# A change to a kernel

A Trainium2 kernel in Tile. Each change is traced through the code before it is run; then its result is given, and at the end why.

## The inputs

From the reference program:

~~~python
D_MODEL = 1024
BATCH = 1
SEQ = 1024
DEPTH = 1
HEAD_DIM = 64
Q_BLOCK = 128
RMS_EPS = 1e-6
NEG_INF = -1e30
FORCE_SCORE = 1e9
N_BUCKETS = 32
BUCKET_EXACT = 16
BUCKET_MAX_DIST = 2048
A_HEADS = 4
A_CMP_LEN = 32
A_CMP_STRIDE = 16
A_PHI_HIDDEN = 128
A_SEL_BLOCK = 64
A_SEL_TOPK = 16
A_WINDOW = 512
B_GROUPS = ((128, 1), (512, 4), (2048, 16))
B_HEADS_PER_GROUP = 2
B_HEADS = B_HEADS_PER_GROUP * len(B_GROUPS)
C_HEADS = 4
D_HEADS = 4
D_Q_LORA = 256
D_KV_LORA = 128
D_NOPE = 64
D_ROPE = 32
D_VDIM = 64
ROPE_THETA = 10000.0
D_FF = 2816
FFN_CONV_WIDTH = 3
N_BRANCHES = 4
IN_SPLITS = (
    A_HEADS * HEAD_DIM,
    6 * HEAD_DIM,
    3 * A_HEADS,
    3 * B_HEADS * HEAD_DIM,
    3 * C_HEADS * HEAD_DIM,
    C_HEADS,
    D_Q_LORA,
    D_KV_LORA,
    D_ROPE,
)
D_IN = sum(IN_SPLITS)
A_OUT = A_HEADS * HEAD_DIM
B_OUT = B_HEADS_PER_GROUP * HEAD_DIM
C_OUT = C_HEADS * HEAD_DIM
D_OUT = D_HEADS * D_VDIM
kernel_name = 'hybrid_nsa_dilated_fox_mla_block'
~~~

The reference program's inputs, by name, type and shape:

~~~text
x: float32 [1, 1024, 1024]
rel_bias_table: float32 [32, 10]
norm_attn_pre: float32 [1, 1024]
norm_attn_post: float32 [1, 1024]
norm_ffn_pre: float32 [1, 1024]
norm_ffn_post: float32 [1, 1024]
w_in: float32 [1, 1024, 2992]
nsa_cmp_pos: float32 [1, 32, 64]
nsa_phi_k_w1: float32 [1, 2048, 128]
nsa_phi_k_w2: float32 [1, 128, 64]
nsa_phi_v_w1: float32 [1, 2048, 128]
nsa_phi_v_w2: float32 [1, 128, 64]
fox_forget_bias: float32 [1, 4]
mla_q_norm: float32 [1, 256]
mla_kv_norm: float32 [1, 128]
mla_w_uq: float32 [1, 256, 384]
mla_w_ukv: float32 [1, 128, 512]
w_branch_a: float32 [1, 256, 1024]
w_branch_b: float32 [1, 128, 1024]
w_branch_c: float32 [1, 256, 1024]
w_branch_d: float32 [1, 256, 1024]
w_merge_gate: float32 [1, 4, 1024, 1024]
w_o: float32 [1, 1024, 1024]
ffn_w_up: float32 [1, 1024, 5632]
ffn_conv_w: float32 [1, 3, 5632]
ffn_conv_b: float32 [1, 5632]
ffn_w_down: float32 [1, 2816, 1024]
~~~

## The kernel

This version passes the check below. Parts that the changes do not touch are left out, as marked.

~~~python
import math
from contextlib import ExitStack
import numpy as np
import concourse.bass as bass
from concourse import mybir
F32 = mybir.dt.float32
F32R = mybir.dt.float32r
BF16 = mybir.dt.bfloat16
AF = mybir.ActivationFunctionType
ALU = mybir.AluOpType
PSUM = bass.MemoryType.PSUM
DRAM = bass.MemoryType.DRAM
D = 1024
S = 1024
KT = 8
FF = 2816
NJ = FF // 128
EPS = 1e-6
NEG = -1e30
CLAMP = 1e20
# ... lines 21 to 26 stand in the diff
RLEN = 1920
def _buckets(dist):
    dist = np.maximum(dist, 0)
    d = np.maximum(dist, 1).astype(np.float64)
    large = 16 + np.floor(np.log(d / 16) / math.log(2048 / 16) * 16).astype(np.int64)
    return np.where(dist < 16, dist, np.minimum(large, 31))
def shape_constants():
    c = {}
    i = np.arange(RLEN)
    dist = np.where(i < 1280, 1023 - i, np.where(i < 1792, 4 * (255 - (i - 1280)), 16 * (63 - (i - 1792))))
    onehot = np.zeros((32, RLEN), np.float32)
    onehot[_buckets(dist), i] = 1.0
    c["onehot"] = onehot
    ok = np.zeros((ROWS, RLEN), bool)
# ... lines 41 to 45 left out
    inv = (np.float32(10000.0) ** (-np.arange(0, 32, 2, dtype=np.float32) / np.float32(32))).astype(np.float32)
    ang = np.arange(S, dtype=np.float32)[:, None] * inv[None, :]
    tm = lambda v: v.astype(np.float32).reshape(8, 128, 16).transpose(1, 0, 2)
    c["rot"] = np.ascontiguousarray(np.stack([tm(np.cos(ang)), tm(np.sin(ang))], 1))
    t = np.arange(S)
    cc = np.arange(64)
    okc = (16 * cc[None, :] + 31 <= t[:, None]) & (cc[None, :] < 63)
    c["cmpmask"] = np.ascontiguousarray(
        np.where(okc, 0.0, NEG).astype(np.float32).reshape(8, 128, 64).transpose(1, 0, 2))
    p = np.arange(128)
    tri = (p[:, None] <= p[None, :]).astype(np.float32)
    c["misc"] = np.concatenate([np.eye(128, dtype=np.float32), tri, np.ones((128, 128), np.float32)], 1)
# ... lines 58 to 64 left out
def body(tc, a, out):
    nc = tc.nc
    ctx = ExitStack()
    pool = lambda name, bufs=1, **kw: tc.tile_pool(name=name, bufs=bufs, **kw)
    A, V, G, T, SP = nc.scalar, nc.vector, nc.gpsimd, nc.tensor, nc.sync
    drp = ctx.enter_context(pool("drp", space=DRAM))
    rows_d = drp.tile([ROWS, RLEN], F32, name="rows_d")
    skew_d = [drp.tile([129 * 1281], F32, name=f"skew_d{i}") for i in range(6)]
# ... lines 73 to 88 stand in the diff
    ident, tri, ones = miscc[:, 0:128], miscc[:, 128:256], miscc[:, 256:384]
    def split_weights(hi, lo, raw, eng, scale):
        if scale == 1.0:
            A.copy(hi, raw)
            eng.tensor_tensor(lo, raw, hi.bitcast(F32), op=ALU.subtract)
        else:
            A.mul(hi, raw, scale)
            V.scalar_tensor_tensor(lo, raw, scale, hi.bitcast(F32), op0=ALU.mult, op1=ALU.subtract)
    def load_weights(src, shape, pool_=None, scale=1.0, eng=None):
        pool_ = pool_ or wp
        raw = wp.tile([128] + shape, F32, name="wraw", tag="wraw", bufs=2)
        SP.dma_start(raw, src)
        hi = pool_.tile([128] + shape, F32R, name="whi", tag="whi", bufs=2)
        lo = pool_.tile([128] + shape, F32R, name="wlo", tag="wlo", bufs=2)
        split_weights(hi, lo, raw, eng or V, scale)
        return hi, lo
    def gemm(ps, lhs, rhs, kts):
        n = len(kts)
        for ii, kt in enumerate(kts):
            lh, ll = lhs(kt)
            rh, rl = rhs(kt)
# ... lines 110 to 128 stand in the diff
        pss = c1.enter_context(pool("pss", bufs=2, space=PSUM))
        psf = c1.enter_context(pool("psf", bufs=1, space=PSUM))
        pst = c1.enter_context(pool("pst", bufs=2, space=PSUM))
        psv = c1.enter_context(pool("psv", bufs=1, space=PSUM))
        def bank(shape=(128, 512), dt=F32):
            return psd.tile(list(shape), dt, name="pd", tag="pd")
        def tile4(name, tag, shape=(128, S), dt=F32R):
            return ap.tile(list(shape), dt, name=name, tag=tag, bufs=BUFS[tag])
        def fill_tile(i):
            br, m = FILL[i]
            raw = ap.tile([128, KT, 128], F32, name="fraw", tag="fraw", bufs=1)
            SP.dma_start(raw, a["wg"][br, m])
            fh = ap.tile([128, KT, 128], F32R, name="fh", tag="fh", bufs=1)
            fl = ap.tile([128, KT, 128], F32R, name="fl", tag="fl", bufs=1)
            with tc.high_priority(offset=-LOW):
                split_weights(fh, fl, raw, G, 1.0)
                for hf in range(2):
                    ps = psf.tile([128, 512], F32, name="pf", tag="pf")
                    gemm(ps, lambda k: (fh[:, k], fl[:, k]), h_half(hf), range(KT))
                    t = ap.tile([128, 512], F32, name="ft", tag="ft", bufs=1)
                    A.activation(t, ps, AF.Tanh, scale=0.5)
                    A.dma_start(gate_d[i][:, 512 * hf:512 * hf + 512], t)
        fills = iter(range(len(FILL)))
        def fill():
# ... lines 153 to 193 stand in the diff
        for c in range(0, RLEN, 480):
            oh = ap.tile([32, 2, 480], F32, name="oh", tag="P", bufs=BUFS["P"])
            SP.dma_start(oh[:, 0], a["onehot"][:, c:c + 480])
            SP.dma_start(oh[0:ROWS, 1], a["rowmask"][:, c:c + 480])
            ps = bank()
            T.matmul(ps[0:ROWS, 0:480], tab, oh[:, 0], start=True, stop=True)
            rsb = ap.tile([ROWS, 480], F32, name="rsb", tag="P", bufs=BUFS["P"])
            V.tensor_tensor(rsb, ps[0:ROWS, 0:480], oh[0:ROWS, 1], op=ALU.add)
            A.dma_start(rows_d[:, c:c + 480], rsb)
        def skew(dst, row, c0, n, parts, pitch):
            A.dma_start(bass.AP(tensor=dst.tensor, offset=dst.offset, ap=[[pitch, parts], [1, n]]),
                         bass.AP(tensor=rows_d.tensor, offset=rows_d.offset + row * RLEN + c0, ap=[[0, parts], [1, n]]))
# ... lines 206 to 211 left out
        SP.dma_start(cmpmask, a["cmpmask"])
        dmf = ap.tile([128, 2, 384], F32, name="dmf", tag="bias", bufs=BUFS["bias"])
        SP.dma_start(dmf, a["diagmask"])
# ... lines 215 to 221 left out
        def toeplitz(row):
            t, src = bias_tile(), skew_d[row]
            SP.dma_start(t, bass.AP(tensor=src.tensor, offset=src.offset + 127, ap=[[1280, 128], [1, 1152]]))
            return t
        def project(src, scale=1.0):
            hi, lo = load_weights(src, [KT, 128], scale=scale, eng=G)
# ... lines 228 to 231 left out
        def cs(hf):
# ... lines 233 to 246 left out
        def q_pair(src, kind="n"):
            qs = [ap.tile([128, S], F32R, name="qs", tag="qs", bufs=BUFS["qs"]) for _ in range(2)]
# ... lines 249 to 252 left out
        def k_pair(src, kind="n", shared=False):
            ks = [ap.tile([128, S], F32R, name="ks", tag="ks", bufs=BUFS["ks"]) for _ in range(2)]
# ... lines 255 to 268 left out
        def v_pair(src, kind="n"):
            vt = ap.tile([128, S], F32, name="vt", tag="vt", bufs=BUFS["vt"])
            for hf, ps in project(src):
                A.copy(permuted(vt, hf, kind), psin(ps, kind))
            vs = ap.tile([128, 2, 8, 128], F32R, name="vs", tag="vs", bufs=BUFS["vs"])
            for hb in range(2):
                tp = pst.tile([128, 4, 2, 64], F32, name="vtp", tag="pt")
# ... lines 276 to 279 left out
                hi, lo = vs[:, :, 4 * hb:4 * hb + 4, 0:64], vs[:, :, 4 * hb:4 * hb + 4, 64:128]
# ... lines 281 to 283 left out
        def softmax_rows(chunks, clamp=BIG, stat=None, two=False):
            P = ap.tile([128, S], F32, name="P", tag="P", bufs=BUFS["P"])
            nm = ap.tile([128, 8], F32, name="nm", tag="nm", bufs=BUFS["nm"])
            prev, c0 = clamp, 0
            for i, (passes, n, bias) in enumerate(chunks):
                ps = pss.tile([128, 512], F32, name="ps", tag="ps")
# ... lines 290 to 296 left out
                V.tensor_tensor_reduce(P[:, c0:c0 + n], ps[:, 0:n], bias, -1.0, prev, ALU.add, ALU.min,
                                       accum_out=m)
# ... lines 299 to 303 left out
        def normalize(P, n, den, nm, gate=None, guard=False):
# ... lines 305 to 312 left out
        def pv(pvt, P2, blocks, first, last):
# ... lines 314 to 316 left out
            for bl in groups:
# ... lines 318 to 322 left out
                at = {x: i for i, x in enumerate(slots)}
                i0 = 1 if holes and at[holes[0]] == 0 else 0
                i1 = len(slots) - (1 if holes and i0 == 0 else 0)
                tp = pst.tile([128, 4, 128], F32, name="ptp", tag="pt")
# ... lines 327 to 329 left out
                th = ap.tile([128, 4, 128], F32R, name="th", tag="th", bufs=BUFS["th"])
                tl = ap.tile([128, 4, 128], F32R, name="tl", tag="tl", bufs=BUFS["tl"])
# ... lines 332 to 336 left out
                for b, (_, _, vs) in enumerate(bl):
# ... lines 338 to 345 left out
                    if la:
                        T.matmul(pvt, vs, ph, start=False, stop=True)
        def fold(dst, pvt, e):
            tmp = ap.tile([128, 256], F32, name="fo", tag="fo", bufs=BUFS["fo"])
            o_, s_ = slice(64 * e, 64 * e + 64), slice(64 - 64 * e, 128 - 64 * e)
            A.copy(tmp[o_], pvt[s_])
            V.tensor_tensor(dst, pvt[o_], tmp[o_], op=ALU.add)
        def new_pv():
            return psv.tile([128, 256], F32, name="pvt", tag="pv")
        def q_passes(qs, e, ks, kl, qb, k0, n):
            q = slice(128 * qb, 128 * qb + 128)
            r = slice(64 * e, 64 * e + 64)
            return [(qs[:, q], ks[:, k0:k0 + n], 0), (qs[r, q], kl[r, k0:k0 + n], 0)]
# ... lines 359 to 362 left out
            n1 = 256 if n - 256 <= 512 else 512
            return [(k0, n - n1), (k1 - n1, n1)]
        def causal_chunks(mk, qb, k0, k1, bias):
            o = 896 - 128 * qb
            return [(mk(qb, c, max(n, 256)), n, bias[:, o + c:o + c + n]) for c, n in cuts(k0, k1)]
        def causal_blocks(vs, k1):
            return [((128 * b, 128 * b), 128, vs[:, b]) for b in range(k1 - 1)] + [
                ((None, 128 * (k1 - 1)), 128, vs[:, k1 - 1])]
# ... lines 371 to 381 stand in the diff
            ss = ap.tile([128, 1], F32, name="lss", tag="lss", bufs=BUFS["lss"])
            A.activation(sq[:, 0:ncol], ps[:, c0:c0 + ncol], AF.Square, accum_out=ss)
            A.activation(ss, ss, AF.Sqrt, bias=epst[:, 0:1], scale=1.0 / dim)
            V.reciprocal(ss, ss)
            V.tensor_scalar(sq[:, 0:ncol], ps[:, c0:c0 + ncol], ss, None, op0=ALU.mult)
            bs = slice(128 * b, 128 * b + 128)
            tp = pst.tile([128, 2, 128], F32, name="ltp", tag="pt")
            for k in range(ncol // 128):
                T.transpose(tp[:, k], sq[:, 128 * k:128 * k + 128], ident)
                hi, lo = dst[k]
                g = latg[:, gcol + k:gcol + k + 1]
                A.activation(hi[:, bs], tp[:, k], AF.Copy, scale=g)
                V.scalar_tensor_tensor(lo[:, bs], tp[:, k], g, hi[:, bs].bitcast(F32), op0=ALU.mult, op1=ALU.subtract)
        latg = ap.tile([128, 3], F32, name="latg")
        SP.dma_start(latg, a["latg"])
        rot = ap.tile([128, 2, 8, 16], F32, name="rot")
        SP.dma_start(rot, a["rot"])
        def rotate(x, n):
            xv, (b0, nb, nh) = x, n
            c = rot[:, 0, b0:b0 + nb, None, :].to_broadcast([128, nb, nh, 16])
            s_ = rot[:, 1, b0:b0 + nb, None, :].to_broadcast([128, nb, nh, 16])
            x1, x2 = xv[:, :, :, 0:16], xv[:, :, :, 16:32]
            t = ap.tile([128, 4, 256], F32, name="rt", tag="P", bufs=BUFS["P"])
            tv = [t[:, i, 0:nb * nh * 16].rearrange("p (b h d) -> p b h d", b=nb, h=nh) for i in range(4)]
            V.tensor_tensor(tv[0], x1, c, op=ALU.mult)
            V.tensor_tensor(tv[1], x2, s_, op=ALU.mult)
            V.tensor_tensor(tv[2], x2, c, op=ALU.mult)
            V.tensor_tensor(tv[3], x1, s_, op=ALU.mult)
            V.tensor_tensor(x1, tv[0], tv[1], op=ALU.subtract)
# ... lines 411 to 422 stand in the diff
        V.tensor_scalar(gate, gate, 1.0, 0.5, op0=ALU.add, op1=ALU.mult)
        fb = ap.tile([128, 4], F32, name="fb")
        SP.dma_start(fb, a["fbias"])
        z = ap.tile([128, 8, 4], F32, name="z")
        V.tensor_tensor(z, sm[:, :, 44:48], fb[:, None, :].to_broadcast([128, 8, 4]), op=ALU.add)
        zn = ap.tile([128, 8, 4], F32, name="zn")
        A.activation(zn, z, AF.Abs)
        A.activation(zn, zn, AF.Exp, scale=-1.0)
        A.activation(zn, zn, AF.Ln, bias=1.0)
        V.tensor_scalar(z, z, 0.0, None, op0=ALU.min)
        V.tensor_tensor(z, z, zn, op=ALU.subtract)
        cum = ap.tile([128, 8, 4], F32, name="cum")
        zf = z.rearrange("p b h -> p (b h)")
        pt1 = pst.tile([128, 64], F32, name="cumps", tag="pt")
        T.matmul(pt1[:, 0:32], tri, zf, start=True, stop=True)
        T.matmul(pt1[:, 32:64], ones, zf, start=True, stop=True)
        tot = ap.tile([128, 8, 4], F32, name="tot")
        V.memset(tot[:, 0], 0.0)
        for b in range(1, 8):
            V.tensor_tensor(tot[:, b], pt1[:, 32 + 4 * b - 4:32 + 4 * b], tot[:, b - 1], op=ALU.add)
        V.tensor_tensor(cum.rearrange("p b h -> p (b h)"), pt1[:, 0:32], tot.rearrange("p b h -> p (b h)"), op=ALU.add)
# ... lines 444 to 447 left out
        for hf, ps in project(a["win"][0]):
# ... lines 449 to 456 left out
        w2 = ap.tile([128, 192], F32, name="w2")
# ... lines 458 to 470 left out
        V.tensor_tensor(u, hx, hx, op=ALU.mult)
        V.tensor_scalar(u, u, 0.044715, 1.0, op0=ALU.mult, op1=ALU.add)
        V.tensor_tensor(u, u, hx, op=ALU.mult)
        A.activation(u, u, AF.Tanh, scale=math.sqrt(2.0 / math.pi))
        V.scalar_tensor_tensor(u, u, 1.0, hx, op0=ALU.add, op1=ALU.mult)
        V.tensor_scalar(u, u, 0.5, None, op0=ALU.mult)
# ... lines 477 to 479 left out
        ps = bank()
# ... lines 481 to 483 left out
        ps = bank()
# ... lines 485 to 489 left out
        raw = wp.tile([128, 512], F32, name="wraw", tag="wraw", bufs=2)
# ... lines 491 to 501 left out
        for b in range(8):
            ps = bank((128, 256))
            bs = slice(128 * b, 128 * b + 128)
# ... lines 505 to 510 left out
        raw = wp.tile([128, 2, 384], F32, name="wraw", tag="wraw", bufs=2)
        SP.dma_start(raw, a["wuq"])
        A.copy(wq[0], raw)
        V.tensor_tensor(wq[1], raw, wq[0].bitcast(F32), op=ALU.subtract)
        qt = [tile4("qt", "kl" if i < 3 else "bias", (128, 2, 4, 96), F32) for i in range(4)]
        for b in range(8):
            ps = bank((128, 384))
            bs = slice(128 * b, 128 * b + 128)
# ... lines 519 to 528 left out
        for hb in range(2):
            tp = pst.tile([96, 512], F32, name="krp", tag="pt")
# ... lines 531 to 535 left out
        for pr in range(2):
            QD, KD = [], []
            for e in range(2):
                kd = [tile4("kd", "ks") for _ in range(2)]
                src = kn[pr][64 * e:64 * e + 64]
# ... lines 541 to 544 left out
                    tmp = tile4("kt", "P", (64, S), F32)
# ... lines 546 to 550 left out
                for hb in range(2):
                    tp = pst.tile([96, 512], F32, name="qtp", tag="pt")
# ... lines 553 to 559 left out
            ot = new_ot()
            for e in range(2):
# ... lines 562 to 565 left out
                for g in range(4):
                    pvt = new_pv()
                    P2 = []
                    for qb in (2 * g, 2 * g + 1):
                        P, n, den, nm = softmax_rows(causal_chunks(mk, qb, 0, 128 * qb + 128, causal))
# ... lines 571 to 575 left out
        ks, kl = k_pair(a["win"][1], shared=True)
        va = v_pair(a["win"][2])
        for pr in range(2):
            qs = q_pair(a["win"][3 + pr])
            ot = new_ot()
            for e in range(2):
# ... lines 582 to 584 left out
                for g in range(4):
# ... lines 586 to 588 left out
                    for qb in (2 * g, 2 * g + 1):
                        P, n, den, nm = softmax_rows(causal_chunks(mk, qb, 0, 128 * qb + 128, bias))
# ... lines 591 to 595 left out
                    for qb in (2 * g, 2 * g + 1):
# ... lines 597 to 599 left out
                        P, n, den, nm = softmax_rows(ch)
# ... lines 601 to 610 left out
                    for qb in (2 * g, 2 * g + 1):
                        P, n, den, nm = softmax_rows(
# ... lines 613 to 618 left out
        for pr in range(2):
            ks, kl = k_pair(a["win"][6 + 3 * pr])
            qs = q_pair(a["win"][5 + 3 * pr])
            vc = v_pair(a["win"][7 + 3 * pr])
            ot = new_ot()
            for e in range(2):
# ... lines 625 to 627 left out
                for hb in range(2):
                    tp = pst.tile([128, 4, 128], F32, name="ctp", tag="pt")
# ... lines 630 to 632 left out
                for g in range(4):
                    pvt = new_pv()
                    P2 = []
                    for qb in (2 * g, 2 * g + 1):
# ... lines 637 to 643 left out
                        P, n, den, nm = softmax_rows(ch)
# ... lines 645 to 651 left out
        ks, kl = k_pair(a["win"][12])
        qs = q_pair(a["win"][11])
        vb = v_pair(a["win"][13])
        ot0 = new_ot()
        for e in range(2):
            fill()
            bias = toeplitz(4 + e)
            for g in range(4):
# ... lines 660 to 662 left out
                for qb in (2 * g, 2 * g + 1):
                    P, n, den, nm = softmax_rows(causal_chunks(mk, qb, max(0, 128 * qb - 128), 128 * qb + 128, bias),
# ... lines 665 to 678 left out
        for e in range(2):
# ... lines 680 to 683 left out
            for s_ in range(4):
                p_, st = slice(64 * (s_ % 2), 64 * (s_ % 2) + 64), s_ // 2
# ... lines 686 to 689 left out
            for r4 in range(4):
                pvt = new_pv()
                P2 = []
                for st in range(2):
# ... lines 694 to 697 left out
                    P, n, den, nm = softmax_rows([(ps_, 512, bt[:, st])], stat=(st1[:, qb, e, 0:1], st1[:, qb, e, 1:2]),
# ... lines 699 to 703 left out
        for s_ in range(4):
            src = st1[64 * (s_ % 2):64 * (s_ % 2) + 64].rearrange("p (r t) e c -> p r t (e c)", r=4)
# ... lines 706 to 710 left out
        n0, d0, n1, d1 = st0[:, :, :, 0], st0[:, :, :, 1], st1n[:, :, :, 0], st1n[:, :, :, 1]
        mw = ap.tile([128, 4, 8, 2], F32, name="mw")
        V.tensor_tensor(mw[:, 0], n0, n1, op=ALU.min)
        V.tensor_tensor(mw[:, 1], mw[:, 0], n0, op=ALU.subtract)
        V.tensor_tensor(mw[:, 2], mw[:, 0], n1, op=ALU.subtract)
        A.activation(mw[:, 1:3], mw[:, 1:3], AF.Exp)
        V.tensor_tensor(mw[:, 0], mw[:, 1], d0, op=ALU.mult)
        V.tensor_tensor(mw[:, 3], mw[:, 2], d1, op=ALU.mult)
        V.tensor_tensor(mw[:, 0], mw[:, 0], mw[:, 3], op=ALU.add)
        V.reciprocal(mw[:, 0], mw[:, 0])
        V.tensor_tensor(mw[:, 1], mw[:, 1], mw[:, 0], op=ALU.mult)
        V.tensor_tensor(mw[:, 2], mw[:, 2], mw[:, 0], op=ALU.mult)
        wx = {}
        for i in (1, 2):
            wx[i] = tile4("wx", "P", (128, 8, 2, 64), F32)
            V.tensor_copy(wx[i], mw[:, i].unsqueeze(3).to_broadcast([128, 8, 2, 64]))
        for hb in range(2):
            for i in (1, 2):
                tp = pst.tile([128, 4, 128], F32, name="wtp", tag="pt")
                for b in range(4):
                    T.transpose(tp[:, b], wx[i][:, 4 * hb + b].rearrange("p e d -> p (e d)"), ident)
                tv = tp.rearrange("p b k -> p (b k)")
                if i == 1:
                    V.tensor_tensor(ot0[:, cs(hb)], ot0[:, cs(hb)], tv, op=ALU.mult)
                else:
                    V.tensor_tensor(permuted(ot1, hb, "u"), permuted(ot1, hb, "u"), psin(tv, "u"), op=ALU.mult)
# ... lines 737 to 745 stand in the diff
        for br, f0, nk in branches:
            for k in range(nk):
                raw = p2.tile([128, S], F32, name="oraw", tag="oraw", bufs=2)
                A.dma_start(raw, o_d[f0 + 128 * k:f0 + 128 * k + 128, :])
                oh = p2.tile([128, S], F32R, name=f"oh{br}{k}")
                ol = p2.tile([128, S], F32R, name=f"ol{br}{k}")
                split_weights(oh, ol, raw, V, 1.0)
                O[br, k] = oh, ol
        for m in range(KT):
            braw = p2.tile([128, 7, 128], F32, name="braw", tag="braw", bufs=1)
            SP.dma_start(braw, a["wbr"][m])
            bh = p2.tile([128, 7, 128], F32R, name="bh", tag="bh", bufs=1)
            bl = p2.tile([128, 7, 128], F32R, name="bl", tag="bl", bufs=1)
            split_weights(bh, bl, braw, V, 1.0)
            for bi, (br, f0, nk) in enumerate(branches):
                kt0 = f0 // 128
                early = (br, m) in FILL
                if not early:
                    gh, gl = load_weights(a["wg"][br, m], [KT, 128])
                for hf in range(2):
                    c = slice(512 * hf, 512 * hf + 512)
                    t = p2.tile([128, 512], F32, name="tg", tag="tg", bufs=4)
                    if early:
                        SP.dma_start(t, gate_d[FILL.index((br, m))][:, c])
                    else:
                        pg = psg.tile([128, 512], F32, name="pg", tag="pg")
                        gemm(pg, lambda k: (gh[:, k], gl[:, k]), h_half(hf), range(KT))
                        A.activation(t, pg, AF.Tanh, scale=0.5)
                    pb = psg.tile([128, 512], F32, name="pb", tag="pb")
# ... lines 775 to 846 stand in the diff
            def up(j, s, hf):
                if (j, s) not in wts:
# ... lines 849 to 857 stand in the diff
                if hf == 0:
                    cr = p4.tile([128, 2], F32, name="cr", tag="cr", bufs=8)
                    V.tensor_copy(cr, ps[:, 510:512])
                    carry[j, s] = cr
                else:
                    cr = carry[j, s]
                    V.scalar_tensor_tensor(o[:, 0:2], cr, w[:, 0:1], o[:, 0:2], op0=ALU.mult, op1=ALU.add)
                    V.scalar_tensor_tensor(o[:, 0:1], cr[:, 1:2], w[:, 1:2], o[:, 0:1], op0=ALU.mult, op1=ALU.add)
                conv[s] = o
                if s == 1:
                    A.activation(conv[0], conv[0], AF.Silu)
                    V.tensor_tensor(act[j][hf], conv[0], conv[1], op=ALU.mult)
            for js in [(0, 1)] + [(j,) for j in range(2, NJ)]:
                for hf in range(2):
# ... lines 872 to 928 stand in the diff
    pair = lambda base, p: rg((base + 128 * p, base + 128 * p + 128))
    tiles = [rg((256, 384)), rg((384, 448), (512, 576)), rg((448, 512), (576, 640)), pair(0, 0), pair(0, 1)]
    for p in range(2):
        tiles += [pair(1804, p), pair(2060, p), pair(2316, p)]
# ... lines 933 to 942 stand in the diff
    r["cpos"] = np.concatenate([pos, pos], 0)
    w1 = [f(n).reshape(32, 64, 128).transpose(1, 0, 2) for n in ("nsa_phi_k_w1", "nsa_phi_v_w1")]
    r["phi_w1"] = np.concatenate(w1, 0)
    r["phi_w2"] = np.concatenate([f("nsa_phi_k_w2"), f("nsa_phi_k_w2"), f("nsa_phi_v_w2")], 1)
    r["wuq"] = ktile(f("mla_w_uq"))
    ukv = f("mla_w_ukv").reshape(128, 4, 2, 64)
    r["wukv"] = np.concatenate([ukv[:, :, 0].reshape(128, 256), ukv[:, :, 1].reshape(128, 256)], 1)
    mt = lambda w: np.stack([ktile(w[:, 128 * m:128 * m + 128]) for m in range(w.shape[1] // 128)])
# ... lines 951 to 962 stand in the diff
    import concourse.bacc as bacc
    import concourse.tile as tile
    from concourse.bass_utils import run_bass_kernel_spmd
    nc = bacc.Bacc("TRN2", target_bir_lowering=False, num_devices=1, dynamic_dma_scratch_size=1024)
    arrays = layouts(inputs)
    aps = {k: nc.dram_tensor("in_" + k, v.shape, mybir.dt.from_np(v.dtype), kind="ExternalInput").ap()
           for k, v in arrays.items()}
    out = nc.dram_tensor("out_0", (D, S), F32, kind="ExternalOutput").ap()
# ... lines 971 to 974 stand in the diff
~~~

## The check

Each version is built for the chip and then run in the instruction-level simulator with its race detector on. The run must end, and the outputs must be finite and agree with the reference within bounds. A version can fail by a data race, a semaphore race, a deadlock, NaN or inf, wrong values, a read of memory that it has not written, or a refusal by the build. The simulator fills memory that was never written with NaN and refuses most reads of bytes that still belong to an earlier tile. Tile gives a tile its slot at its first write; tiles of one tag take their slots in the order in which the code first writes them, while other ready work may be reordered; a deadlock over slots is found when the kernel is built.

## Change 1, to the kernel above

~~~diff
--- before.py
+++ after.py
@@ -21,6 +21,7 @@
 BIG = 3.0e38
 ROWS = 10
 NFILL = 12
+TM = 432
 FILL = [(br, m) for br in (1, 2) for m in range(8)][:NFILL]
 LOW = 10 ** 6
 BUFS = dict(qs=4, ks=4, kl=3, vs=2, vt=1, P=4, th=2, tl=2, bias=2, ot=2, fo=2, nm=8, lsq=1, lss=4, y=8, hh=8)
@@ -73,16 +74,14 @@
     skew1_d = [drp.tile([65 * 516], F32, name=f"skew1_d{i}") for i in range(2)]
     skew2_d = [drp.tile([65 * 129], F32, name=f"skew2_d{i}") for i in range(2)]
     o_d = drp.tile([896, S], F32, name="o_d")
-    x1_d = drp.tile([D, S], F32, name="x1_d")
+    x1_d = drp.tile([S, D], F32, name="x1_d")
     st_d = drp.tile([S, 4], F32, name="st_d")
     gate_d = [drp.tile([128, S], F32, name=f"gate_d{i}") for i in range(len(FILL))]
     cp = ctx.enter_context(pool("const"))
     wp = ctx.enter_context(pool("wp"))
     hp = ctx.enter_context(pool("hp"))
-    HB = 2 * KT * 2
-    def half_tile(name, dt=F32R):
-        return hp.tile([128, 512], dt, name=name, tag="h", bufs=HB)
-    gains = cp.tile([128, 4, KT], F32, name="gains")
+    def big_tile(name, dt=F32R):
+        return hp.tile([128, KT, 512], dt, name=name, tag="h", bufs=4)
     epst = cp.tile([128, 1], F32, name="epst")
     V.memset(epst, EPS)
     miscc = cp.tile([128, 384], F32, name="miscc")
@@ -110,19 +109,25 @@
             T.matmul(ps, lh, rh, start=ii == 0, stop=False)
             T.matmul(ps, lh, rl, start=False, stop=False)
             T.matmul(ps, ll, rh, start=False, stop=ii == n - 1)
-    def column_sums(ps, terms):
-        for b in range(4):
-            for i, t in enumerate(terms):
-                T.matmul(ps[:, b:b + 1], t[:, 128 * b:128 * b + 128], ones[:, 0:1],
-                         start=i == 0, stop=i == len(terms) - 1)
-    def rstd_rows(ps, small, sums, dim):
-        A.activation(small, sums, AF.Sqrt, bias=epst[:, 0:1], scale=1.0 / dim)
-        V.reciprocal(small, small)
-        for b in range(4):
-            T.transpose(ps[:, 128 * b:128 * b + 128], small[:, b:b + 1].to_broadcast([128, 128]), ident)
-    H = [[None] * KT for _ in range(2)]
+    def row_rstd(rs, sums):
+        A.activation(rs, sums, AF.Sqrt, bias=epst[:, 0:1], scale=1.0 / D)
+        V.reciprocal(rs, rs)
+    def gain_rows(i, pool_, **kw):
+        g = pool_.tile([128, D], F32, name=f"grow{i}", **kw)
+        SP.dma_start(g, bass.AP(tensor=a["gains"].tensor, offset=a["gains"].offset + i * D, ap=[[0, 128], [1, D]]))
+        return g
+    def to_features(src, psp, tag, dst, b):
+        hi, lo = dst
+        c = slice(128 * b, 128 * b + 128)
+        for kh in range(0, KT, 4):
+            tp = psp.tile([128, 4, 128], F32, name="tp", tag=tag)
+            for k in range(4):
+                T.transpose(tp[:, k], src[:, 128 * (kh + k):128 * (kh + k) + 128], ident)
+            A.copy(hi[:, kh:kh + 4, c], tp)
+            V.tensor_tensor(lo[:, kh:kh + 4, c], tp, hi[:, kh:kh + 4, c].bitcast(F32), op=ALU.subtract)
+    H = [(big_tile(f"hh{hf}"), big_tile(f"hl{hf}")) for hf in range(2)]
     def h_half(hf):
-        return lambda kt: H[hf][kt]
+        return lambda kt: (H[hf][0][:, kt], H[hf][1][:, kt])
     with ExitStack() as c1:
         ap = c1.enter_context(pool("attn"))
         psd = c1.enter_context(pool("psd", bufs=2, space=PSUM))
@@ -153,41 +158,41 @@
             i = next(fills, None)
             if i is not None:
                 fill_tile(i)
-        def weights_256(src):
-            hi = ap.tile([128, KT, 256], F32R, name="w2hi", tag="vs", bufs=2)
-            lo = ap.tile([128, KT, 256], F32R, name="w2lo", tag="vs", bufs=2)
-            for k in range(0, KT, 4):
-                raw = wp.tile([128, 4, 256], F32, name="wraw", tag="wraw", bufs=2)
-                SP.dma_start(raw, src[:, k:k + 4])
-                split_weights(hi[:, k:k + 4], lo[:, k:k + 4], raw, G, 1.0)
-            return hi, lo
-        xs = [[tile4(f"x{hf}{k}", "qs" if hf == 0 else "ks", (128, 2, 512), F32) for k in range(KT // 2)] for hf in range(2)]
-        def load_x(hf):
-            for k in range(KT // 2):
-                SP.dma_start(xs[hf][k], a["xT"][256 * k:256 * k + 256, 512 * hf:512 * hf + 512].rearrange(
-                    "(k p) t -> p k t", p=128))
-        load_x(0)
+        def weights_tm(src):
+            w = {}
+            big = [ap.tile([128, 4, TM], F32R, name="w4", tag="vs", bufs=BUFS["vs"]) for _ in range(2)]
+            for i in range(4):
+                raw = wp.tile([128, 2, TM], F32, name="wraw", tag="wraw", bufs=2)
+                SP.dma_start(raw, src[:, 2 * i:2 * i + 2])
+                if i < 2:
+                    hi, lo = big[0][:, 2 * i:2 * i + 2], big[1][:, 2 * i:2 * i + 2]
+                else:
+                    hi, lo = [tile4("w2", "bias" if i == 2 else "ot", (128, 2, TM)) for _ in range(2)]
+                split_weights(hi, lo, raw, G, 1.0)
+                for k in range(2):
+                    w[2 * i + k] = hi[:, k], lo[:, k]
+                if i % 2 == 0 and i < 4:
+                    load_x()
+            return w
+        xs = []
+        def load_x():
+            b = len(xs)
+            x = tile4(f"x{b}", "qs" if b < 4 else "ks", (128, S), F32)
+            SP.dma_start(x, a["x"][128 * b:128 * b + 128, :])
+            xs.append(x)
+        load_x()
         SP.dma_start(miscc, a["misc"])
-        SP.dma_start(gains, a["gains"])
-        wkvm = weights_256(a["wkvm"])
-        load_x(1)
-        for hf in range(2):
-            sqs = []
-            for k in range(KT // 2):
-                sq = tile4("sq0", "P", (128, 2, 512), F32)
-                A.activation(sq, xs[hf][k], AF.Square)
-                sqs += [sq[:, 0], sq[:, 1]]
-            pss_ = bank()
-            column_sums(pss_, sqs)
-            psr = bank()
-            rstd_rows(psr, ap.tile([128, 4], F32, name="rs0", tag="rs0", bufs=2), pss_[:, 0:4], D)
-            for k in range(KT):
-                ht = ap.tile([128, 512], F32, name="ht", tag="th" if k % 2 else "tl", bufs=2)
-                V.scalar_tensor_tensor(ht, xs[hf][k // 2][:, k % 2], gains[:, 0, k:k + 1], psr, op0=ALU.mult, op1=ALU.mult)
-                hi, lo = half_tile(f"hh{hf}{k}"), half_tile(f"hl{hf}{k}")
-                A.copy(hi, ht)
-                (G if k % 3 == 1 else V).tensor_tensor(lo, ht, hi.bitcast(F32), op=ALU.subtract)
-                H[hf][k] = hi, lo
+        g0 = gain_rows(0, ap, tag="vt", bufs=BUFS["vt"])
+        wtm = weights_tm(a["wtm"])
+        while len(xs) < 8:
+            load_x()
+        for b in range(8):
+            hn = tile4("hn", "P", (128, S), F32)
+            rs = ap.tile([128, 2], F32, name="rs0", tag="rs0", bufs=2)
+            A.activation(hn, xs[b], AF.Square, accum_out=rs[:, 0:1])
+            row_rstd(rs[:, 1:2], rs[:, 0:1])
+            V.scalar_tensor_tensor(hn, xs[b], rs[:, 1:2], g0, op0=ALU.mult, op1=ALU.mult)
+            to_features(hn, pst, "pt", H[b // 4], b % 4)
         fill()
         tab = ap.tile([32, ROWS], F32, name="tab")
         SP.dma_start(tab, a["tab"])
@@ -371,11 +376,10 @@
         def new_ot():
             return ap.tile([128, S], F32, name="ot", tag="ot", bufs=BUFS["ot"])
         def project_tm(w):
-            hi, lo = w
             for b in range(8):
-                ps = bank((128, 256))
+                ps = bank((128, TM))
                 bs = slice(128 * (b % 4), 128 * (b % 4) + 128)
-                gemm(ps, lambda kt: (H[b // 4][kt][0][:, bs], H[b // 4][kt][1][:, bs]), lambda kt: (hi[:, kt], lo[:, kt]), range(KT))
+                gemm(ps, lambda kt: (H[b // 4][0][:, kt, bs], H[b // 4][1][:, kt, bs]), lambda kt: w[kt], range(KT))
                 yield b, ps
         def normed_latent(ps, c0, ncol, b, dim, dst, gcol):
             sq = ap.tile([128, 256], F32, name="lsq", tag="lsq", bufs=BUFS["lsq"])
@@ -411,12 +415,11 @@
             V.tensor_tensor(x2, tv[2], tv[3], op=ALU.add)
         kvn = (tile4("kvnhi", "kl"), tile4("kvnlo", "kl"))
         sm = ap.tile([128, 8, 48], F32, name="sm")
-        for b, ps in project_tm(wkvm):
+        qn = [(tile4("qnhi", "qs"), tile4("qnlo", "qs")) for _ in range(2)]
+        for b, ps in project_tm(wtm):
             V.tensor_copy(sm[:, b], ps[:, 128:176])
             normed_latent(ps, 0, 128, b, 128, [kvn], 2)
-        qn = [(tile4("qnhi", "qs"), tile4("qnlo", "qs")) for _ in range(2)]
-        for b, ps in project_tm(weights_256(a["wqlat"])):
-            normed_latent(ps, 0, 256, b, 256, qn, 0)
+            normed_latent(ps, 176, 256, b, 256, qn, 0)
         fill()
         gate = ap.tile([128, 8, 12], F32, name="gate")
         A.activation(gate, sm[:, :, 32:44], AF.Tanh, scale=0.5)
@@ -737,9 +740,8 @@
                     o0 = psin(ot0[:, cs(hb)], "u")
                     V.tensor_tensor(o0, o0, permuted(ot1, hb, "u"), op=ALU.add)
         A.dma_start(o_d[256:384, :], ot0)
-    cm = ExitStack()
-    mp = cm.enter_context(pool("mp"))
-    merged = [mp.tile([128, S], F32, name=f"mg{m}") for m in range(KT)]
+    hq = ctx.enter_context(pool("hq"))
+    merged = [hq.tile([128, KT, 512], F32, name=f"mg{hf}", tag="g", bufs=2) for hf in range(2)]
     with pool("p2") as p2, pool("psg", bufs=4, space=PSUM) as psg:
         branches = ((3, 640, 2), (0, 0, 2), (2, 384, 2), (1, 256, 1))
         O = {}
@@ -775,72 +777,59 @@
                     gemm(pb, lambda k: (bh[:, kt0 + k], bl[:, kt0 + k]),
                          lambda k: (O[br, k][0][:, c], O[br, k][1][:, c]), range(nk))
                     if bi == 0:
-                        V.scalar_tensor_tensor(merged[m][:, c], t, 1.0, pb, op0=ALU.add, op1=ALU.mult)
+                        V.scalar_tensor_tensor(merged[hf][:, m], t, 1.0, pb, op0=ALU.add, op1=ALU.mult)
                     else:
                         V.scalar_tensor_tensor(t, t, 1.0, pb, op0=ALU.add, op1=ALU.mult)
-                        G.tensor_tensor(merged[m][:, c], merged[m][:, c], t, op=ALU.add)
-    H2 = [[None] * KT for _ in range(2)]
-    with pool("p3") as p3, pool("psk", bufs=4, space=PSUM) as psk:
-        M = [[None] * KT for _ in range(2)]
+                        G.tensor_tensor(merged[hf][:, m], merged[hf][:, m], t, op=ALU.add)
+    H2 = [None, None]
+    with pool("p3") as p3, pool("psk", bufs=2, space=PSUM) as psk:
+        M = []
         for hf in range(2):
+            mh, ml = big_tile(f"mh{hf}"), big_tile(f"ml{hf}")
             for k in range(KT):
-                mh, ml = half_tile(f"mh{hf}{k}"), half_tile(f"ml{hf}{k}")
-                src = merged[k][:, 512 * hf:512 * hf + 512]
-                A.mul(mh, src, 0.5)
-                V.scalar_tensor_tensor(ml, src, 0.5, mh.bitcast(F32), op0=ALU.mult, op1=ALU.subtract)
-                M[hf][k] = mh, ml
-        def t3(name, tag, bufs):
-            return p3.tile([128, 512], F32, name=name, tag=tag, bufs=bufs)
-        def rows_of(terms):
-            sums = psk.tile([128, 4], F32, name="cs", tag="cs", bufs=1)
-            column_sums(sums, terms)
-            ps = psk.tile([128, 512], F32, name="rr", tag="rr", bufs=2)
-            rstd_rows(ps, p3.tile([128, 4], F32, name="rs", tag="rs", bufs=2), sums, D)
-            return ps
-        class Squares:
-            def __init__(self, keep):
-                self.keep, self.terms = keep, []
-            def add(self, y, eng):
-                sq = t3("sq", "sq", 10)
-                A.activation(sq, y, AF.Square)
-                if self.keep or not self.terms:
-                    self.terms.append(sq)
-                else:
-                    eng.tensor_tensor(self.terms[0], self.terms[0], sq, op=ALU.add)
-        for hf in range(2):
-            c = slice(512 * hf, 512 * hf + 512)
-            ys = []
-            sq = Squares(hf == 1)
-            for m in range(KT):
-                wh, wl = load_weights(a["wo"][m], [KT, 128])
-                ps = psk.tile([128, 512], F32, name="pk", tag="pk")
-                gemm(ps, lambda k: (wh[:, k], wl[:, k]), lambda k: M[hf][k], range(KT))
-                y = t3("y", "y", 16)
-                V.tensor_copy(y, ps)
-                sq.add(ps, G)
-                ys.append(y)
-            rb = rows_of(sq.terms)
-            sq = Squares(hf == 1)
-            for m in range(KT):
-                xt = t3("xt", "xt", 8)
-                SP.dma_start(xt, a["xT"][128 * m:128 * m + 128, c])
-                V.scalar_tensor_tensor(ys[m], ys[m], gains[:, 1, m:m + 1], rb, op0=ALU.mult, op1=ALU.mult)
-                (G if m % 2 == 0 else V).tensor_tensor(ys[m], ys[m], xt, op=ALU.add)
-                A.dma_start(x1_d[128 * m:128 * m + 128, c], ys[m])
-                sq.add(ys[m], G)
-            rb = rows_of(sq.terms)
-            for m in range(KT):
-                t = t3("ht", "xt", 8)
-                V.scalar_tensor_tensor(t, ys[m], gains[:, 2, m:m + 1], rb, op0=ALU.mult, op1=ALU.mult)
-                hi, lo = half_tile(f"h2h{hf}{m}"), half_tile(f"h2l{hf}{m}")
-                A.copy(hi, t)
-                (G if m % 2 == 1 else V).tensor_tensor(lo, t, hi.bitcast(F32), op=ALU.subtract)
-                H2[hf][m] = hi, lo
-    cm.close()
+                A.mul(mh[:, k], merged[hf][:, k], 0.5)
+                V.scalar_tensor_tensor(ml[:, k], merged[hf][:, k], 0.5, mh[:, k].bitcast(F32),
+                                       op0=ALU.mult, op1=ALU.subtract)
+            M.append((mh, ml))
+        wo = []
+        for k in range(KT):
+            hi, lo = p3.tile([128, D], F32R, name=f"woh{k}"), p3.tile([128, D], F32R, name=f"wol{k}")
+            raw = wp.tile([128, D], F32, name="wraw", tag="wraw", bufs=2)
+            SP.dma_start(raw, a["wo"][128 * k:128 * k + 128, :])
+            split_weights(hi, lo, raw, G, 1.0)
+            wo.append((hi, lo))
+        g1, g2 = gain_rows(1, p3), gain_rows(2, p3)
+        for b in range(8):
+            hf = b // 4
+            c = slice(128 * (b % 4), 128 * (b % 4) + 128)
+            if b % 4 == 0:
+                H2[hf] = tuple(hq.tile([128, KT, 512], F32R, name="h2a", tag="g", bufs=2) if hf == 0 else big_tile("h2b")
+                               for _ in range(2))
+            x = p3.tile([128, D], F32, name="xt", tag="xt", bufs=3)
+            SP.dma_start(x, a["x"][128 * b:128 * b + 128, :])
+            ps = psk.tile([128, D], F32, name="pk", tag="pk", bufs=2)
+            for n in range(2):
+                w = slice(512 * n, 512 * n + 512)
+                gemm(ps[:, w], lambda k: (M[hf][0][:, k, c], M[hf][1][:, k, c]),
+                     lambda k: (wo[k][0][:, w], wo[k][1][:, w]), range(KT))
+            y = p3.tile([128, D], F32, name="y", tag="y", bufs=3)
+            rs = p3.tile([128, 4], F32, name="rs", tag="rs", bufs=4)
+            A.activation(y, ps, AF.Square, accum_out=rs[:, 0:1])
+            row_rstd(rs[:, 1:2], rs[:, 0:1])
+            V.scalar_tensor_tensor(y, ps, rs[:, 1:2], g1, op0=ALU.mult, op1=ALU.mult)
+            (V if b == 7 else G).tensor_tensor(x, y, x, op=ALU.add)
+            A.dma_start(x1_d[128 * b:128 * b + 128, :], x)
+            A.activation(y, x, AF.Square, accum_out=rs[:, 2:3])
+            row_rstd(rs[:, 3:4], rs[:, 2:3])
+            V.scalar_tensor_tensor(y, x, rs[:, 3:4], g2, op0=ALU.mult, op1=ALU.mult)
+            to_features(y, psk, "tp", H2[hf], b % 4)
     with pool("p4") as p4:
         cw = p4.tile([128, 2 * NJ, 4], F32, name="cw")
         SP.dma_start(cw, a["convw"])
-        act = [[p4.tile([128, 512], F32, name=f"act{j}{hf}") for hf in range(2)] for j in range(NJ)]
+        g3 = gain_rows(3, p4)
+        spare = [big_tile(f"act{hf}", F32) for hf in range(2)]
+        act = [[spare[hf][:, j] if j < KT else p4.tile([128, 512], F32, name=f"act{j}{hf}") for hf in range(2)]
+               for j in range(NJ)]
         wpools = [wp, p4]
         with pool("psu", bufs=4, space=PSUM) as psu:
             conv, wts, carry = {}, {}, {}
@@ -849,9 +838,9 @@
                     wts[j, s] = load_weights(a["wup"][2 * j + s], [KT, 128], pool_=wpools[j % 2])
                 wh, wl = wts[j, s]
                 ps = psu.tile([128, 512], F32, name="pu", tag="pu")
-                gemm(ps, lambda k: (wh[:, k], wl[:, k]), lambda k: H2[hf][k], range(KT))
+                gemm(ps, lambda k: (wh[:, k], wl[:, k]), lambda k: (H2[hf][0][:, k], H2[hf][1][:, k]), range(KT))
                 w = cw[:, 2 * j + s]
-                o = p4.tile([128, 512], F32, name="cv", tag="cv", bufs=5)
+                o = p4.tile([128, 512], F32, name="cv", tag="cv", bufs=4)
                 A.activation(o, ps, AF.Identity, bias=w[:, 3:4], scale=w[:, 2:3])
                 V.scalar_tensor_tensor(o[:, 1:512], ps[:, 0:511], w[:, 1:2], o[:, 1:512], op0=ALU.mult, op1=ALU.add)
                 V.scalar_tensor_tensor(o[:, 2:512], ps[:, 0:510], w[:, 0:1], o[:, 2:512], op0=ALU.mult, op1=ALU.add)
@@ -872,57 +861,73 @@
                     for j in js:
                         up(j, 0, hf)
                         up(j, 1, hf)
-        with pool("psn", bufs=8, space=PSUM) as psn:
+        with pool("psn", bufs=4, space=PSUM) as psn:
+            n0 = 0
             for hf in range(2):
-                c = slice(512 * hf, 512 * hf + 512)
-                ys = []
-                terms = []
-                for mg in range(2):
-                    ps = [psn.tile([128, 512], F32, name="pk", tag="pk") for _ in range(4)]
-                    for k2 in range(NJ // 2):
-                        wh, wl = load_weights(a["wdn"][mg, k2], [2, 512], pool_=wpools[k2 % 2])
-                        for b in range(2):
-                            src = act[2 * k2 + b][hf]
-                            ah = p4.tile([128, 512], F32R, name="ah", tag="cv", bufs=5)
-                            al = p4.tile([128, 512], F32R, name="al", tag="cv", bufs=5)
-                            A.copy(ah, src)
-                            V.tensor_tensor(al, src, ah.bitcast(F32), op=ALU.subtract)
-                            st, sp = k2 + b == 0, k2 == NJ // 2 - 1 and b == 1
-                            for m in range(4):
-                                w = slice(128 * m, 128 * m + 128)
-                                T.matmul(ps[m], wh[:, b, w], ah, start=st, stop=False)
-                                T.matmul(ps[m], wh[:, b, w], al, start=False, stop=False)
-                                T.matmul(ps[m], wl[:, b, w], ah, start=False, stop=sp)
-                    for m in range(4):
-                        y = half_tile("y", F32)
-                        V.tensor_copy(y, ps[m])
-                        sq = half_tile("sq", F32)
-                        A.activation(sq, ps[m], AF.Square)
-                        if hf == 1 or not terms:
-                            terms.append(sq)
-                        else:
-                            G.tensor_tensor(terms[0], terms[0], sq, op=ALU.add)
-                        ys.append(y)
-                sums = psn.tile([128, 4], F32, name="cs", tag="pk")
-                column_sums(sums, terms)
-                rb = psn.tile([128, 512], F32, name="rsp", tag="pk")
-                rstd_rows(rb, p4.tile([128, 4], F32, name="rs", tag="rs", bufs=2), sums, D)
-                for m in range(KT):
-                    xt = half_tile("xt", F32)
-                    SP.dma_start(xt, x1_d[128 * m:128 * m + 128, c])
-                    V.scalar_tensor_tensor(ys[m], ys[m], gains[:, 3, m:m + 1], rb, op0=ALU.mult, op1=ALU.mult)
-                    (G if m % 3 == 1 else V).tensor_tensor(ys[m], ys[m], xt, op=ALU.add)
-                    (A if m % 2 else SP).dma_start(out[128 * m:128 * m + 128, c], ys[m])
+                ps = [psn.tile([128, D], F32, name="pk", tag="pk") for _ in range(4)]
+                xt = [None] * 4
+                def part(js, b, n):
+                    c, w = slice(128 * b, 128 * b + 128), slice(512 * n, 512 * n + 512)
+                    for j, (wh, wl), (ah, al) in js:
+                        st, sp = j == 0, j == NJ - 1
+                        T.matmul(ps[b][:, w], ah[:, c], wh[:, w], start=st, stop=False)
+                        T.matmul(ps[b][:, w], ah[:, c], wl[:, w], start=False, stop=False)
+                        T.matmul(ps[b][:, w], al[:, c], wh[:, w], start=False, stop=sp)
+                last = 2 if hf == 0 else 4
+                tail = []
+                for j in range(NJ):
+                    if j % 4 == 0:
+                        at = hq.tile([128, KT, 512], F32R, name="at", tag="g", bufs=2)
+                    if hf == 1 and j == NJ - last:
+                        wl4 = big_tile("wl4", F32R), big_tile("wl4", F32R)
+                    raw = wp.tile([128, D], F32, name="wraw", tag="wraw", bufs=2)
+                    SP.dma_start(raw, a["wdn"][128 * j:128 * j + 128, :])
+                    if hf == 1 and j >= NJ - last:
+                        i = j - (NJ - last)
+                        wh, wl = [t.rearrange("p k t -> p (k t)")[:, D * i:D * i + D] for t in wl4]
+                    else:
+                        wh, wl = [wpools[j % 2].tile([128, D], F32R, name=n, tag=n, bufs=2) for n in ("whi", "wlo")]
+                    split_weights(wh, wl, raw, V, 1.0)
+                    ah, al = at[:, 2 * (j % 4)], at[:, 2 * (j % 4) + 1]
+                    A.copy(ah, act[j][hf])
+                    V.tensor_tensor(al, act[j][hf], ah.bitcast(F32), op=ALU.subtract)
+                    e = (j, (wh, wl), (ah, al))
+                    if j < NJ - last:
+                        for b in range(4):
+                            for n in range(2):
+                                part([e], b, n)
+                    else:
+                        tail.append(e)
+                for b in range(4):
+                    t = 512 * hf + 128 * b
+                    x = p4.tile([128, D], F32, name="xt", tag="xt", bufs=2)
+                    SP.dma_start(x, x1_d[t:t + 128, :])
+                    for n in range(2):
+                        part(tail, b, n)
+                    y = p4.tile([128, D], F32, name="y", tag="y", bufs=2)
+                    rs = p4.tile([128, 4], F32, name="rs", tag="rs", bufs=4)
+                    for n in range(2):
+                        w = slice(512 * n, 512 * n + 512)
+                        A.activation(y[:, w], ps[b][:, w], AF.Square, accum_out=rs[:, n:n + 1])
+                    V.tensor_tensor(rs[:, 2:3], rs[:, 0:1], rs[:, 1:2], op=ALU.add)
+                    row_rstd(rs[:, 3:4], rs[:, 2:3])
+                    for n in range(2):
+                        w = slice(512 * n, 512 * n + 512)
+                        V.scalar_tensor_tensor(y[:, w], ps[b][:, w], rs[:, 3:4], g3[:, w], op0=ALU.mult, op1=ALU.mult)
+                    for n in range(2):
+                        w = slice(512 * n, 512 * n + 512)
+                        (G if n else V).tensor_tensor(y[:, w], y[:, w], x[:, w], op=ALU.add)
+                        (SP if n else A).dma_start(out[t:t + 128, w], y[:, w])
     ctx.close()
 def layouts(i):
     f = lambda n: np.ascontiguousarray(np.asarray(i[n])[0])
     r = {}
-    r["xT"] = np.ascontiguousarray(np.asarray(i["x"])[0].T)
+    r["x"] = np.ascontiguousarray(np.asarray(i["x"])[0])
     tab = np.asarray(i["rel_bias_table"])
     r["tab"] = tab
     vec = lambda v: np.ascontiguousarray(v.reshape(-1, 128).T)
     r["gains"] = np.ascontiguousarray(np.stack(
-        [vec(f(n)) for n in ("norm_attn_pre", "norm_attn_post", "norm_ffn_pre", "norm_ffn_post")], 1))
+        [f(n) for n in ("norm_attn_pre", "norm_attn_post", "norm_ffn_pre", "norm_ffn_post")]))
     win = f("w_in")
     ktile = lambda w: np.ascontiguousarray(w.reshape(-1, 128, w.shape[1]).transpose(1, 0, 2))
     rg = lambda *ab: np.concatenate([np.arange(x, y) for x, y in ab])
@@ -933,10 +938,7 @@
     for g in range(3):
         tiles += [pair(652, g), pair(1036, g), pair(1420, g)]
     r["win"] = np.stack([ktile(win[:, c]) for c in tiles])
-    kvm = np.zeros((D, 256), win.dtype)
-    kvm[:, :176] = win[:, rg((2832, 2992), (640, 652), (2572, 2576))]
-    r["wkvm"] = ktile(kvm)
-    r["wqlat"] = ktile(win[:, 2576:2832])
+    r["wtm"] = ktile(win[:, rg((2832, 2992), (640, 652), (2572, 2576), (2576, 2832))])
     r["latg"] = np.concatenate([vec(f("mla_q_norm")), vec(f("mla_kv_norm"))], 1)
     r["fbias"] = np.ascontiguousarray(np.broadcast_to(f("fox_forget_bias"), (128, 4)))
     pos = f("nsa_cmp_pos").T
@@ -951,12 +953,12 @@
     wg = f("w_merge_gate")
     r["wg"] = np.stack([mt(wg[b]) for b in range(4)])
     r["wbr"] = mt(np.concatenate([f("w_branch_" + b) for b in "abcd"], 0))
-    r["wo"] = mt(f("w_o"))
+    r["wo"] = f("w_o")
     up = mt(f("ffn_w_up"))
     r["wup"] = np.ascontiguousarray(up.reshape(2, NJ, 128, KT, 128).transpose(1, 0, 2, 3, 4)).reshape(2 * NJ, 128, KT, 128)
     cw = np.concatenate([f("ffn_conv_w"), f("ffn_conv_b")[None]], 0)
     r["convw"] = np.ascontiguousarray(cw.reshape(4, 2, NJ, 128).transpose(3, 2, 1, 0)).reshape(128, 2 * NJ, 4)
-    r["wdn"] = np.ascontiguousarray(f("ffn_w_down").reshape(NJ // 2, 2, 128, 2, 512).transpose(3, 0, 2, 1, 4))
+    r["wdn"] = f("ffn_w_down")
     r.update(shape_constants())
     return {k: np.ascontiguousarray(v) for k, v in r.items()}
 def kernel(**inputs):
@@ -971,4 +973,4 @@
     with tile.TileContext(nc) as tc:
         body(tc, aps, out)
     r = run_bass_kernel_spmd(nc, [{"in_" + k: v for k, v in arrays.items()}], core_ids=[0])
-    return np.ascontiguousarray(r.results[0]["out_0"].T)[None]
+    return np.ascontiguousarray(r.results[0]["out_0"])[None]
~~~

### Trace

1. Hunks in order.
 - Constants: `TM = 432`.
 - Setup: `x1_d` becomes [S, D]; `gains` goes; `half_tile` (32 x 2 KiB) becomes `big_tile` (tag "h", 4 x 16 KiB).
 - Helpers: `column_sums` and `rstd_rows` go; `row_rstd`, `gain_rows`, `to_features` come; `H` becomes two pairs of [128, 8, 512].
 - Attention start: `weights_tm` (tags vs, bias, ot), `load_x` (qs, ks), `g0` (vt), a norm per 128 tokens (P, pt).
 - `project_tm`: one pass of 432 columns; `qn` allocated earlier.
 - Merge: `hq` pool, tag "g", 2 x 16 KiB, replaces `mp`.
 - p3: token-major output projection, 2-bank PSUM tiles.
 - p4: `act` partly in "h", `cv` 5 to 4, token-major down projection.
 - Layouts: `x`, `gains`, `wtm`, `wo`, `wdn`; the result is no longer transposed.

2. Input norm. `load_x` runs once, then at i=0 and i=2 of `weights_tm`, then until eight: b=0..3 fill qs, b=4..7 fill ks, four slots each. `A.activation(hn, xs[b], AF.Square, accum_out=rs[:, 0:1])` writes rs column 0; `row_rstd` reads it with scale 1/D and writes column 1; the next line overwrites hn with x * rstd * g0. `g0` reads row 0 of `gains`, now stacked as (4, 1024), with partition step 0. A repeated source is allowed. Gain lies along features on the free axis, so the product is right.

3. `to_features`, b=0: kh=0 and 4, four transposes into a [128, 4, 128] F32 tile of 2048 bytes, one bank. `hi[:, kh:kh + 4, c]` gets feature 128(kh+k)+p, token 128b. b=5 goes to `H[1]`, columns 128:256; b=7 to 384:512. The subtraction has one PSUM and one SBUF input, which VectorE accepts. `h_half` returns `H[hf][0][:, kt]`, [128, 512]. All columns are written before use. Closes.

4. `weights_tm`: i=0,1 fill `big[0]` and `big[1]` at 0:2 and 2:4, 6912 bytes each against the 8192 of a vs slot. i=2 takes both bias slots (3456 of 4608 bytes), i=3 both ot slots. Keys 0..7 all exist. Columns: 160+12+4+256 = 432; kv latent 0:128, `sm` 128:176, query latent 176:432. 432 fp32 is 1728 bytes, one bank. `qn` takes four qs slots once x0..x3 are consumed; its first writes go hi0, lo0, hi1, lo1, as allocated. Closes.

5. Does holding both bias slots deadlock? `dmf` has tag "bias" and is written in the code before `project_tm`, the last reader of w2. project_tm needs wtm, H, pd, pt, lsq, lss, kl, qs, sm, epst, ident and latg; none is produced from dmf in printed lines. Tile may move ready work past a write that waits for its slot, so project_tm can run first and then free bias. A cycle would need dmf's consumers to claim something that project_tm needs, such as a pd or pt tile, ahead of it; lines 215 to 221 are left out. The printed lines show none. The suspicion closes as far as printed, with some doubt. In the printed lines the ot slots are next wanted by `new_ot`, after project_tm.

6. Tag "h" in write order: H (4), M (4), h2b (2), act (2), wl4 (2). M needs H released: last read in p2's gate gemm. h2b is first written in `to_features` at b=4, when M[0] was last read by b=3's gemm: two slots. act needs M[1], last read at b=7, before p4. wl4 is first written at hf=1, j=18, after h2b's last read in `up`. No tile waits for its own successor. Closes.

7. Tag "g": merged 0 and 1, h2a hi and lo, then `at`. merged is read only by the M loop, before b=0's to_features. h2a is last read by `up(..., 0)`, before the first `at`. Each `at` holds four j as pairs 2(j%4), 2(j%4)+1. At hf=0 the tail (20, 21) sits in one `at`; at hf=1 the tail (18..21) spans the tiles of j=16 and j=20, exactly two slots, and no later one is asked for. Closes.

8. p3 arithmetic. merged[hf][:, m] holds 512 tokens of feature tile m. For b=5, hf=1, c=128:256: lhs [128 k, 128 tokens], rhs `wo[k][:, w]`; `wo` is now plain rows, contraction by 128k. Good. Norm, gain row 1, residual `x`, x1 rows stored at 128b, then norm with row 2. y is reused by Square only after the residual add read it; Tile orders the WAR. ps is 4 KiB, each matmul stays in one bank; psk uses 2x2 + 2 = 6 banks. ScalarE reads a two-bank operand, which the Trainium skill allows in its advanced-details page (several PSUM banks per instruction).

9. Down projection. psn: 4 x 2 = 8 banks, with psu closed. For each (b, n), start at j=0, stop at j=21. hf=0: loop j 0..19, tail 20, 21. hf=1: loop 0..17, tail 18..21. Each bank holds one group, so no `first_mm` clears another. wl4 is 4096 columns per tile, i=0..3 cuts 1024 each. The hf=0 tail keeps one whi/wlo slot of wp (j=20) and one of p4 (j=21), out of two each; they free at its parts. hf=1's ps waits for hf=0's epilogue, which needs nothing of hf=1. Closes.

10. Epilogue. rs columns 0 and 1 are the half sums, 2 their total, 3 the rstd; every column is written before read. `G.tensor_tensor(y, y, x)` has SBUF operands only. x1_d rows t:t+128 match those written in p3, both through a Tile DRAM tile. `out[t:t + 128, w]` is token-major, and the returned value drops `.T`. Square 1024 x 1024 shapes hide no swap: out is [token, feature]. Closes.

11. Space in p4, per partition. Lower pools: hp 65536, wp 24576, hq 32768, miscc 1536, epst 32 (padded): 124448. p4: cw 704, g3 4096, act 28 x 2048 = 57344, whi and wlo 16384, cv 8192, cr 256, xt 8192, y 8192, rs 128: 103488. Total 227936. The active size is 229376 by the Trainium skill's SBUF page; with `dynamic_dma_scratch_size=1024` that leaves at most 228352, so at most 416 bytes spare. A fifth cv buffer would not fit, so the cut to 4 matters. `up` needs two live cv tiles at a time, so 4 suffice.

12. Space in p3: 124448 + wo 65536 + g1, g2 8192 + xt 12288 + y 12288 + rs 128 = 222880, at most 5472 spare. The 208 KiB figure assumes 16 KiB of scratch; the passing attention pools already exceed it on printed tiles (about 223000), so the reduced scratch is what counts. Attention itself does not grow: hp stays 64 KiB and the borrowed tags keep their maxima.

13. Removed names: `gains`, `half_tile`, `weights_256`, `xT` have no remaining printed use; `vec` still serves `latg`. `load_x` is defined before `weights_tm` is called.

14. Weighing. Numerics, slots and banks close. Two residual risks: the margin of at most 416 bytes of step 11 and dmf behind w2 in step 5. The riskiest new access is w2 in the bias slots ahead of dmf; it closes because `project_tm(wtm)` takes nothing from dmf in the printed code. The forecast is a pass.

Verdict before the run: it passes the check (chance of passing: 80 in 100).

### Result

The version passed the check.

## Why change 1 passed

A near version deadlocked:

~~~text
DeadlockException: Deadlock detected!
Tile grow_10429 (needed by I-10430, InstDMACopy from kernel.py::117) is waiting for a slot of tag 'grow' (without tag= or offset=, a tile's tag is its name) of pool 'p3' (bufs=1); all of that tag's slots are held by grow_10427.
Tile xt_10664 (needed by I-10665, InstDMACopy from kernel.py::809) is waiting for a slot of tag 'xt' (without tag= or offset=, a tile's tag is its name) of pool 'p3' (bufs=3); all of that tag's slots are held by xt_10433, xt_10510, xt_10587.
[cut]
~~~

From that version to this one:

~~~diff
--- before.py
+++ after.py
@@ -114,5 +114,5 @@
         V.reciprocal(rs, rs)
     def gain_rows(i, pool_, **kw):
-        g = pool_.tile([128, D], F32, name="grow", **kw)
+        g = pool_.tile([128, D], F32, name=f"grow{i}", **kw)
         SP.dma_start(g, bass.AP(tensor=a["gains"].tensor, offset=a["gains"].offset + i * D, ap=[[0, 128], [1, D]]))
         return g
~~~

The closest call is tile naming. In p3 the line `g1, g2 = gain_rows(1, p3), gain_rows(2, p3)` makes two gain tiles that must live together: every trip of the b loop reads `g1` in the post-norm and `g2` in the pre-FFN norm. `gain_rows` passes no tag there, so the tag is the tile's name, and the pool has bufs=1. `name=f"grow{i}"` gives `grow1` and `grow2`, two tags with a slot each.

The near version used `name="grow"`. Both tiles then shared one slot. The message says so: `grow_10429` waits for tag 'grow' of pool 'p3' (bufs=1), held by `grow_10427`. The holder is likely `g1`, read until b=7, and the waiter `g2`. At b=0 the line reading `g2` cannot run, so `to_features` and the reuse of the `xt` slots stall behind it; likely for that reason the fourth `xt`, `xt_10664`, finds its three slots held. The rule, that a tile without tag takes its name as tag, is stated in the message.

Elsewhere one name is harmless: `g0` passes `tag="vt"`, and `g3` is alone in p4. The failure is found at build, so nothing reaches a chip.

The trace in hindsight. The trace found no fault, but the place that decides the case was never examined: step 1 gives `g0` its tag, vt, but steps 8 and 12 use the gain rows `g1` and `g2` without asking which tag and slot each gets. Step 12's "g1, g2 8192" silently assumes two slots, which `name=f"grow{i}"` supplies.

The p4 sum recounts to 103488 and the total to 227936; the p3 total to 222880.

Step 5 rested partly on left-out lines 215 to 221 and on reordering; the build's success settles that no slot cycle arises from `dmf` behind `w2`. Step 12's attention figure, "about 223000", also leans on left-out tiles. The pass shows the build accepted the space. One clause of step 7 is false: merged is not read only by the M loop, since `G.tensor_tensor(merged[hf][:, m], merged[hf][:, m], t, op=ALU.add)` in p2 reads it too. That read comes before the M loop, so the step's conclusion about tag "g" stands.

To carry over. When a helper allocates tiles without a tag, check that calls into one pool with bufs=1 whose tiles are alive together produce distinct names, since the name is then the tag.
